# A change to a kernel

A Trainium2 kernel in raw Bass. Each change is traced through the code before it is run; then its result is given, and at the end why.

## The inputs

From the reference program:

~~~python
D_MODEL = 1024
BATCH = 1
SEQ = 1024
DEPTH = 1
PLE_DIM = 256
D_MIX = D_MODEL
GLA_WIDTH = D_MIX // 2
GDN_WIDTH = D_MIX - GLA_WIDTH
GLA_HEADS = 4
GLA_DV = GLA_WIDTH // GLA_HEADS
GLA_DK = GLA_DV // 2
GLA_GATE_RANK = 16
GLA_GATE_NORM = 16.0
GDN_HEADS = 4
GDN_DK = GDN_WIDTH // GDN_HEADS
GDN_DV = GDN_WIDTH // GDN_HEADS
GDN_QKV = 2 * GDN_HEADS * GDN_DK + GDN_HEADS * GDN_DV
CONV_WIDTH = 4
CHUNK = 64
N_EXPERTS = 32
TOP_K = 4
D_FF = D_MODEL
SWIGLU_LIMIT = 7.0
SWIGLU_ALPHA = 1.702
MOE_BLOCK = 128
EPS = 1e-6
IN_SPLITS = (GLA_HEADS * GLA_DK, GLA_HEADS * GLA_DK, GLA_WIDTH, GLA_WIDTH, GLA_GATE_RANK,
             GDN_QKV, GDN_WIDTH, GDN_HEADS, GDN_HEADS)
D_IN = 2 * GLA_HEADS * GLA_DK + 2 * GLA_WIDTH + GLA_GATE_RANK + GDN_QKV + GDN_WIDTH + 2 * GDN_HEADS
kernel_name = 'hybrid_gla_gdn_moe_ple_block'
_drawn_inputs = setup_inputs
def setup_inputs(seed: int = 0) -> dict:
    key = jax.random.key(seed)
    ks = jax.random.split(key, 24)
    f32 = jnp.float32
    def nrm(k, shape, scale):
        return jax.random.normal(k, shape, f32) * scale
    def gain(k, shape):
        return 1.0 + 0.02 * jax.random.normal(k, shape, f32)
    dt = jnp.exp(jax.random.uniform(ks[9], (DEPTH, GDN_HEADS), f32, math.log(1e-3), math.log(1e-1)))
    return {
        'x': nrm(ks[0], (BATCH, SEQ, D_MODEL), 1.0),
        'p': nrm(ks[1], (DEPTH, BATCH, SEQ, PLE_DIM), 1.0),
        'g_mix': gain(ks[2], (DEPTH, D_MODEL)),
        'w_in': nrm(ks[3], (DEPTH, D_MODEL, D_IN), D_MODEL ** -0.5),
        'w_gla_gate': nrm(ks[4], (DEPTH, GLA_GATE_RANK, GLA_HEADS * GLA_DK), GLA_GATE_RANK ** -0.5),
        'b_gla_gate': nrm(ks[5], (DEPTH, GLA_HEADS * GLA_DK), 0.1),
        'g_gla_out': gain(ks[6], (DEPTH, GLA_DV)),
        'w_conv': nrm(ks[7], (DEPTH, CONV_WIDTH, GDN_QKV), CONV_WIDTH ** -0.5),
        'gdn_a_log': jnp.log(jax.random.uniform(ks[8], (DEPTH, GDN_HEADS), f32, 1.0, 16.0)),
        'gdn_dt_bias': dt + jnp.log(-jnp.expm1(-dt)),
        'g_gdn_out': gain(ks[10], (DEPTH, GDN_DV)),
        'w_out': nrm(ks[11], (DEPTH, D_MIX, D_MODEL), D_MIX ** -0.5),
        'g_moe': gain(ks[12], (DEPTH, D_MODEL)),
        'w_router': nrm(ks[13], (DEPTH, D_MODEL, N_EXPERTS), D_MODEL ** -0.5),
        'b_router': nrm(ks[14], (DEPTH, N_EXPERTS), 0.01),
        'w_gate_up': nrm(ks[15], (DEPTH, N_EXPERTS, D_MODEL, 2 * D_FF), D_MODEL ** -0.5),
        'b_gate_up': nrm(ks[16], (DEPTH, N_EXPERTS, 2 * D_FF), 0.01),
        'w_down': nrm(ks[17], (DEPTH, N_EXPERTS, D_FF, D_MODEL), D_FF ** -0.5),
        'b_down': nrm(ks[18], (DEPTH, N_EXPERTS, D_MODEL), 0.01),
        'g_ple_in': gain(ks[19], (DEPTH, D_MODEL)),
        'w_ple_gate': nrm(ks[20], (DEPTH, D_MODEL, D_MODEL), D_MODEL ** -0.5),
        'w_ple_proj': nrm(ks[21], (DEPTH, PLE_DIM, D_MODEL), PLE_DIM ** -0.5),
        'g_ple_post': gain(ks[22], (DEPTH, D_MODEL)),
        'g_final': gain(ks[23], (D_MODEL,)),
    }
def setup_inputs(seed=0):
    import zlib
    import numpy as np
    out = dict(_drawn_inputs(seed))
    spreads = {}
    factors = {'b_gate_up': 8.0,
     'b_down': 8.0,
     'g_ple_in': 21.683,
     'g_ple_post': 21.101,
     'g_final': 8.476}
    for name, (base, spread) in spreads.items():
        noise = np.random.default_rng([zlib.crc32(name.encode()), seed]).standard_normal(out[name].shape)
        drawn = base * np.exp(spread * noise) if base else spread * noise
        out[name] = jnp.asarray(drawn.astype(out[name].dtype))
    for name, factor in factors.items():
        out[name] = (out[name] * factor).astype(out[name].dtype)
    return out
~~~

## The kernel

This version passes the check below. Parts that the changes do not touch are left out, as marked.

~~~python
from contextlib import ExitStack, contextmanager
import numpy as np
import concourse.bass as bass
from concourse import mybir
F32 = mybir.dt.float32
F32R = mybir.dt.float32r
BF16 = mybir.dt.bfloat16
I32 = mybir.dt.int32
U32 = mybir.dt.uint32
ALU = mybir.AluOpType
ACT = mybir.ActivationFunctionType
AX = mybir.AxisListType
P = 128
T, D = 1024, 1024
NT, KT = T // P, D // P
# ... lines 16 to 18 left out
GK = 64
PLE = 256
E, TOPK, FF = 32, 4, 1024
EPS = 1e-6
HALF = 512
C_GQK, C_GV, C_GR, C_GLR, C_QKV, C_DZ, C_DAB = 0, 512, 1024, 1536, 1552, 3088, 3600
NQKV = 12
TAPS = 4
CAP = 192
ROUNDS = -(-T // CAP)
Y_FIRST, Y_ROUND = (E + 1) * CAP, E * CAP
PASSES = ((192, 2), (182, 1), (174, 1), (168, 1), (158, 1), (152, 2), (146, 3), (142, 2), (134, 6), (128, 3), (124, 2),
          (120, 2), (116, 2), (112, 2), (108, 2))
NARROW = sum(ranks for columns, ranks in PASSES if columns > P)
SQ = 32
QUARTERS = P // SQ
PIECE = D // QUARTERS
BLOCKS, BLOCKS_NARROW = CAP // SQ, P // SQ
LEVELS = 6
K_ID, K_TRI, K_CHUNK, K_HALF, K_STRICT, K_ONES, K_LEVEL = 0, 128, 256, 384, 640, 768, 896
K_IOTA = K_LEVEL + LEVELS * P
K_TOK = K_IOTA + CAP
K_E = K_TOK + 2 * NT
K_SPARE = K_E + E
K_BLOCK = K_SPARE + E
K_QUARTER = K_BLOCK + P // 32
K_FOLD = K_QUARTER + 1
K_END = K_FOLD + P
R_MIX, R_PLE, R_BG, R_GLA, R_GDN, R_CONV = 0, 8, 16, 18, 19, 20
R_END = R_CONV + TAPS * NQKV
def constants():
# ... lines 50 to 59 left out
    for l in range(LEVELS):
        m = 1 << l
        block = (i[:, None] // (2 * m)) == (i[None, :] // (2 * m))
# ... lines 63 to 76 left out
    def sem(name):
        sems.append(nc.alloc_semaphore(name=f"{stage}_{name}"))
        return sems[-1]
# ... lines 80 to 84 left out
Y, GN, BETA, BN, EBN, KDS, BKE, SP, AB = range(9)
def keep_running(pe, bank, source, times):
    for _ in range(times):
        pe.matmul(bank, source[:, 0:P], source[:, P:P + HALF], start=True, stop=True)
def project(nc, g, sem):
# ... lines 90 to 96 left out
    with ExitStack() as ph:
        def sb(name, shape, dt=F32):
            return ph.enter_context(nc.sbuf_tensor(name, shape, dt))
# ... lines 100 to 103 left out
        across = sb("project_across", [P, 2, HALF])
# ... lines 105 to 107 left out
        ps = ph.enter_context(nc.psum_tensor("project_psum", [P, 8, HALF], F32))
# ... lines 109 to 112 left out
        turned, n_hi_done, norm_ready, par_turned, par_ready = (sem(n) for n in ("x_turned", "norm_hi", "norm_ready", "par_turned", "par_ready"))
# ... lines 114 to 124 left out
        ident = g.k[:, K_ID:K_ID + P]
# ... lines 126 to 135 left out
        rows = [work[:, i, 0:HALF] for i in range(2)]
# ... lines 137 to 140 left out
        block = ph.enter_context(nc.Block())
        @block.sync
        def _(sp):
# ... lines 144 to 175 left out
        def _(pool):
            pool.memset(g.gqkT[:, 0, 0:P + HALF], 0.0).then_inc(blank, 1)
            for n, u in enumerate(BACK):
                i, h = UNITS[u]
                kind, j = KINDS[i]
                if kind == "gv":
                    pool.wait_ge(gv_kept, n + 1)
                    dst = g.gv_dram
                else:
                    pool.wait_ge(gate_kept, n - 2 * NH + 1)
                    dst = g.gates_dram[0 if kind == "gr" else 1]
                with nc.allow_non_contiguous_dma(reason="the 128 columns of one head"):
                    pool.dma_start(dst.rearrange("(t p) d -> p t d", p=P)[:, 4 * h:4 * h + 4, j * P:(j + 1) * P],
                                   rows[n % 2].rearrange("p (t c) -> p t c", t=4)).then_inc(rows_out[n % 2], 16)
            for s in rows_out:
                pool.wait_ge(s, 16 * len(BACK) // 2)
        @block.tensor
        def _(pe):
# ... lines 194 to 280 left out
        def _(act):
# ... lines 282 to 366 left out
            for u, (i, h) in enumerate(UNITS):
# ... lines 368 to 371 left out
                if kind == "gqk":
                    act.activation(g.gqkT[:, j, cols], src, ACT.Copy,
                                   scale=GK ** -0.5 if j < 2 else 1.0).then_inc(emptied, 1)
# ... lines 375 to 417 left out
        def _(dve):
# ... lines 419 to 428 left out
            def scale(t):
# ... lines 430 to 530 left out
def w_in_pieces(w_in):
    first = {"gqk": C_GQK, "qkv": C_QKV, "gv": C_GV, "gr": C_GR, "dz": C_DZ}
# ... lines 533 to 535 left out
    return np.ascontiguousarray(np.concatenate(cols, axis=1).reshape(KT, P, -1, P).transpose(2, 1, 0, 3).reshape(-1, P, D))
def gla(nc, g, sem):
    STEPS = [("diag", p) for p in range(2)] + [(l, p) for l in range(LEVELS) for p in range(2)]
    with ExitStack() as ph:
        def sb(name, shape, dt=F32):
            return ph.enter_context(nc.sbuf_tensor(name, shape, dt))
# ... lines 542 to 549 left out
        S = sb("gla_states", [P, 2, NC, P])
# ... lines 551 to 554 left out
        ps = ph.enter_context(nc.psum_tensor("gla_psum", [P, 8, HALF], F32))
# ... lines 556 to 563 left out
        ident = g.k[:, K_ID:K_ID + P]
        block = ph.enter_context(nc.Block())
# ... lines 566 to 575 left out
        def _(sp):
            sp.dma_start(g.gv[:], g.gv_dram.rearrange("(t p) d -> p t d", p=P)).then_inc(gv_in, 16)
            for t in range(NT):
                if t >= 2:
                    sp.wait_ge(normed, NH * (t - 1))
                sp.dma_start(gate[:, t % 2, :], g.gates_dram[0].rearrange("(t p) d -> t p d", p=P)[t]).then_inc(gate_in[t % 2], 16)
        @block.gpsimd
        def _(pool):
            def k_distance(n):
                level, p = STEPS[n]
                if n >= 4:
                    pool.wait_ge(q_done, n - 3)
                    pool.wait_ge(k_done, n - 3)
                pool.tensor_tensor(halves(dist[:, n % 2, :], level)[0], middle(level, p), halves(b[:, p, :], level)[0], ALU.subtract).then_inc(k_dist, 1)
            k_distance(2)
            pool.memset(A[:], 0.0).then_inc(zeroed, 1)
            k_distance(3)
            for n in range(2, len(STEPS)):
                level, p = STEPS[n]
                pool.wait_ge(decay_done, n - 1)
                if n >= 4:
                    pool.wait_ge(score_done, 2 * (n - 1))
                else:
                    pool.wait_ge(blanked, 2 * (n - 1))
                pool.tensor_tensor(halves(K[:, n % 2, :], level)[0], halves(g.gqkT[:, 2 + p, :], level)[0], halves(dist[:, n % 2, :], level)[0],
                                   ALU.mult).then_inc(k_done, 1)
                if n + 2 < len(STEPS):
                    k_distance(n + 2)
            pool.memset(qe[:], 0.0).then_inc(rest_zeroed, 1)
            pool.memset(S[:, :, 0, :], 0.0).then_inc(rest_zeroed, 1)
        @block.tensor
        def _(pe):
# ... lines 608 to 683 left out
        def _(act):
# ... lines 685 to 722 left out
        def _(dve):
# ... lines 724 to 796 left out
def delta(nc, g, sem):
    with ExitStack() as ph:
        def sb(name, shape, dt=F32):
            return ph.enter_context(nc.sbuf_tensor("dn_" + name, shape, dt))
# ... lines 801 to 811 left out
        S = sb("state", [P, 2, G])
        stat = sb("stat", [P, 2, NT, NH])
        first_root = sb("first_root", [P, 1])
        ps = ph.enter_context(nc.psum_tensor("dn_psum", [P, 8, HALF], F32))
        wT = E_
        half_rows = [slice(C * r, C * (r + 1)) for r in range(2)]
        ident, tri = g.k[:, K_ID:K_ID + P], g.k[:, K_TRI:K_TRI + P]
        def heads(ap):
            return ap.rearrange("p (h c) -> p h c", h=NH)
        def narrow(ap):
# ... lines 822 to 848 left out
        block = ph.enter_context(nc.Block())
        @block.sync
        def _(sp):
            sp.wait_ge(w_kept, 2 * NT)
            for t in range(NT):
                if t >= 2:
                    sp.wait_ge(normed, NH * (t - 1))
                for rows, other in (half_rows, half_rows[::-1]):
                    sp.dma_start(tmp[rows, NORM_GATE[t % 2], :], g.gates_dram[1].rearrange("(t p) d -> t p d", p=P)[t][other]).then_inc(gate_in[t % 2], 16)
        @block.gpsimd
        def _(pool):
# ... lines 860 to 892 left out
        def _(pe):
# ... lines 894 to 1033 left out
        def _(act):
# ... lines 1035 to 1040 left out
            for t in range(NT):
# ... lines 1042 to 1044 left out
                for h in range(NH):
                    act.activation(bk[:, t, h * P:(h + 1) * P], ps[:, KN, h * P:(h + 1) * P], ACT.Copy,
                                   scale=small[:, BKE, t, h:h + 1]).then_inc(nat_done, 1)
                    act.activation(g.qkvT[:, NH + h, t * P:(t + 1) * P], ps[:, KN, h * P:(h + 1) * P], ACT.Copy,
                                   scale=small[:, KDS, t, h:h + 1]).then_inc(nat_done, 1)
# ... lines 1050 to 1052 left out
                for h in range(NH):
                    act.activation(g.qkvT[:, 2 * NH + h, t * P:(t + 1) * P], ps[:, VN, h * P:(h + 1) * P], ACT.Copy,
                                   scale=small[:, BETA, t, h:h + 1]).then_inc(v_done, 1)
# ... lines 1056 to 1069 left out
            for t in range(NT):
                act.wait_ge(sol_done, 2 * t + 1)
                for r in range(2):
                    act.copy(wT[:, t, :].rearrange("p (h r c) -> p h r c", h=NH, r=2)[:, :, r, :], narrow(ps[:, w_bank(t) + r, 0:H])).then_inc(w_kept, 1)
            act.activation(first_root[:], g.eps[:, 0:1], ACT.Sqrt)
            def keep_out(t):
                act.wait_ge(o_turned, t + 1)
                for r, other in enumerate(half_rows[::-1]):
                    act.activation(g.mixB[:, :, t * P + other.start:t * P + other.stop], narrow(ps[:, 6 + r, 0:H]), ACT.Copy,
                                   scale=g.par[:, R_GDN:R_GDN + 1]).then_inc(o_kept, 1)
            for t in range(NT):
# ... lines 1081 to 1085 left out
                act.activation(stat[:, 1, t, :], stat[:, 0, t, :], ACT.Sqrt, scale=1.0 / P, bias=g.eps[:, 0:1]).then_inc(roots, 1)
# ... lines 1087 to 1090 left out
        def _(dve):
            def scale(t):
# ... lines 1093 to 1097 left out
            for t in range(NT):
# ... lines 1099 to 1115 left out
                for rows in half_rows:
                    dve.tensor_tensor(narrow(LT[rows, t, :]), heads(ps[rows, KK[t % 2], :])[:, :, rows], heads(tmp[rows, 4, :])[:, :, rows], ALU.mult).then_inc(prod, 1)
# ... lines 1118 to 1160 left out
def route(nc, g, sem):
    with ExitStack() as ph:
        def sb(name, shape, dt=F32):
            return ph.enter_context(nc.sbuf_tensor("rt_" + name, shape, dt))
# ... lines 1165 to 1171 left out
        rows = xnT[:, 0:4]
# ... lines 1173 to 1185 left out
        ps = ph.enter_context(nc.psum_tensor("rt_psum", [P, 8, HALF], F32))
        ident = g.k[:, K_ID:K_ID + P]
        w_out_in = [sem(f"w_out_in{i}") for i in range(KT // 2)]
        w_in_s, bc_in, rows_in = sem("router_in"), sem("broadcasts_in"), sem("bias_rows_in")
# ... lines 1190 to 1192 left out
        proj, summed, squared, rooted, inv_done, normed = (sem(n) for n in ("projected", "summed", "squared", "rooted", "inverse", "normed"))
        turned, kept, logits, logit_sb, top_done, index_done, index_f, hot_done, chosen_done = (sem(n) for n in (
            "turned", "kept", "logits", "logit_kept", "top", "top_index", "top_index_f", "hot", "chosen"))
# ... lines 1196 to 1201 stand in the diff
        def _(sp):
            for i, s in enumerate(w_out_in):
                sp.dma_start(w_out[:, 2 * i:2 * i + 2, :], g.w_out.rearrange("a (k p) n -> p (a k) n", p=P)[:, 2 * i:2 * i + 2, :]).then_inc(s, 16)
            for t in range(2):
                sp.dma_start(xt[:, t], g.x.rearrange("(t p) d -> t p d", p=P)[t]).then_inc(x_in[t], 16)
            sp.dma_start(w_router[:], g.w_router.rearrange("a (k p) n -> p (a k) n", p=P)).then_inc(w_in_s, 16)
            sp.dma_start(gain[:], g.g_moe.rearrange("a d -> (a d)").partition_broadcast(P)).then_inc(bc_in, 16)
            sp.dma_start(b_router[:], g.b_router.rearrange("a d -> (a d)").partition_broadcast(P)).then_inc(bc_in, 16)
            sp.dma_start(rows[:, 0:4], g.b_gate_up.rearrange("a e (j c) -> (a e j) c", c=P).rearrange("(q r) c -> r q c", r=P)).then_inc(rows_in, 16)
            sp.dma_start(down_rows, g.b_down.rearrange("a e n -> (a e) n")).then_inc(rows_in, 16)
            for i in range(7):
                sp.dma_start(ring_slot(g, i).rearrange("p (k n) -> p k n", k=KT), weight_source(g, 0, i)).then_inc(g.w_in_ring[i], 16)
            for t in range(NT):
                if t >= 2:
                    sp.wait_ge(summed, t - 1)
                    sp.dma_start(xt[:, t % 2], g.x.rearrange("(t p) d -> t p d", p=P)[t]).then_inc(x_in[t % 2], 16)
                if t >= 1:
                    sp.wait_ge(normed, t)
                    sp.dma_start(g.xn_dram.rearrange("(t p) d -> t p d", p=P)[t - 1], xn[:, (t - 1) % 2]).then_inc(xn_out[(t - 1) % 2], 16)
            sp.wait_ge(squared, NT)
            sp.wait_ge(b_turned, 1)
            sp.dma_start(ring_slot(g, 7).rearrange("p (k n) -> p k n", k=KT), weight_source(g, 0, 7)).then_inc(g.w_in_ring[7], 16)
            sp.wait_ge(normed, NT)
# ... lines 1225 to 1230 stand in the diff
                pe.wait_ge(rows_in, 32)
                for q in range(4):
                    pe.transpose(ps[:, 6, q * P:(q + 1) * P], rows[:, q], ident)
                for j in range(KT):
                    mm = pe.transpose(ps[:, 7, j * E:(j + 1) * E], down_rows.rearrange("e (c j) -> e j c", j=KT)[:, j], ident[0:E, 0:E])
                mm.then_inc(b_turned, 1)
            def project_tile(t):
                if t >= 2:
                    pe.wait_ge(summed, t - 1)
                for k in range(KT):
# ... lines 1241 to 1243 left out
                    for half in range(2):
                        mm = pe.matmul(ps[:, 2 * (t % 2) + half, :], mix, w_out[:, k, half * HALF:(half + 1) * HALF],
# ... lines 1246 to 1296 left out
        def _(act):
            def keep_turned(t):
                for q in range(2):
                    act.wait_ge(turned, 2 * t + q + 1)
                    if t >= 1:
                        act.wait_ge(parts, t)
                    act.copy(xnT[:, 4 * q:4 * q + 4, :], ps[:, 4 + q, :].rearrange("p (k c) -> p k c", k=4)).then_inc(kept, 1)
            def root(t):
                act.wait_ge(summed, t + 1)
                if t >= 1:
                    act.wait_ge(squared, t)
                act.activation(scratch, g.h[:, t, :], ACT.Square, accum_out=stat[:, 0, t:t + 1]).then_inc(squared, 1)
                act.wait_ge(squared, t + 1)
                act.activation(stat[:, 1, t:t + 1], stat[:, 0, t:t + 1], ACT.Sqrt, scale=1.0 / D, bias=g.eps[:, 0:1]).then_inc(rooted, 1)
            root(0)
            root(1)
            for t in range(NT):
                keep_turned(t)
                act.wait_ge(parts, t + 1)
                if t >= 1:
                    act.wait_ge(logits, t)
                act.copy(parts_T[:], ps[:, 4, 0:P]).then_inc(parts_kept, 1)
                if t + 2 < NT:
                    root(t + 2)
            for t in range(NT):
                act.wait_ge(neg_done, t + 1)
                act.activation(top[:, t, 0:TOPK], top[:, t, 0:TOPK], ACT.Exp, bias=neg[:, t, 0:1], accum_out=neg[:, t, 1:2]).then_inc(exp_done, 1)
        @block.vector
        def _(dve):
            for n, col in enumerate((K_STRICT, K_ONES)):
                dve.tensor_copy(sums_by[:, n, :], g.k[:, col:col + P]).then_inc(sums_ready, 1)
            for rows_of in groups:
                dve.tensor_copy(stack[rows_of, :], ident[rows_of, rows_of]).then_inc(stacked, 1)
            dve.wait_ge(bc_in, 32)
            iota_e = g.k[:, K_E:K_E + E]
            def norm(t):
                dve.wait_ge(proj, t + 1)
                dve.wait_ge(x_in[t % 2], 16 * (t // 2 + 1))
                dve.tensor_tensor(g.h[:, t, :], ps[:, 2 * (t % 2):2 * (t % 2) + 2, :].rearrange("p a c -> p (a c)"), xt[:, t % 2],
                                  ALU.add).then_inc(summed, 1)
# ... lines 1337 to 1392 left out
def weight_pieces(w_gate_up, w_down):
    gu = w_gate_up[0].reshape(E, P, KT, 2, 4, 256).transpose(0, 4, 3, 1, 2, 5).reshape(E, 8, P, KT * 256)
    down = w_down[0].reshape(E, 4, 2, P, P, KT).transpose(0, 1, 3, 2, 5, 4).reshape(E, 4, P, 2 * D)
    return np.ascontiguousarray(gu), np.ascontiguousarray(down)
class Experts:
    GATE_UP = [(0, 1), (2, 3)]
    DOWN = [(4, 0), (4, CAP), (5, 0), (5, CAP), (6, 0), (6, CAP), (7, P), (7, P + CAP)]
    SPARE, LIST = 6, 7
    def __init__(self, nc, g, sem, ph):
        self.nc, self.g = nc, g
        def sb(name, shape, dt=F32):
            return ph.enter_context(nc.sbuf_tensor("ex_" + name, shape, dt))
        self.xT = sb("xT", [P, KT, CAP])
        self.hT = sb("hT", [P, FF // P, CAP])
        self.yT = sb("yT", [P, KT, CAP])
        self.step = sb("step", [P, 2, NT, E])
        self.weigh = sb("weigh", [P, NT, TOPK, E])
        self.rows = sb("rows", [P, BLOCKS, PIECE])
        self.y = sb("y", [P, BLOCKS, PIECE])
# ... lines 1412 to 1415 left out
        self.spare = sb("spare", [P, E])
        self.late = sb("late", [P, E])
        self.base = sb("base", [P, E])
# ... lines 1419 to 1427 stand in the diff
        self.up = sb("up", [P, 2, 2, CAP])
        self.sig = sb("sig", [P, 2, 2, CAP])
        self.ps = ph.enter_context(nc.psum_tensor("ex_psum", [P, 8, HALF], F32))
        self.marked = sem("marked")
        self.list_summed = sem("list_summed")
        self.listed = sem("listed")
        self.spread, self.folded = sem("list_spread"), sem("list_folded")
        self.rows_in = sem("rows_in")
        self.x_turned, self.y_turned = sem("x_turned"), sem("y_turned")
        self.gu_done = sem("gate_up_done")
        self.gu_kept = sem("gate_up_kept")
        self.sig_done = sem("sigmoid")
        self.act_step = sem("activation_steps")
        self.h_done = sem("hT")
# ... lines 1442 to 1448 stand in the diff
        self.order_step, self.order_ready = sem("order_steps"), sem("order_ready")
        self.slot_step, self.slot_prod, self.slot_done = sem("slot_steps"), sem("slot_products"), sem("slots")
        self.share_inv, self.share_done = sem("share_inverse"), sem("shares")
        self.filled = sem("round_rows_filled")
        self.ident = g.k[:, K_ID:K_ID + P]
    def dve_find(self, dve, x, e):
        dve.wait_ge(self.list_summed, x)
        dve.tensor_tensor(self.mark[:], self.g.k[:, K_IOTA:K_IOTA + CAP].unsqueeze(1).to_broadcast([P, NT, CAP]),
                          self.g.place[:, :, bass.ds(e, 1)].to_broadcast([P, NT, CAP]), ALU.is_equal).then_inc(self.marked, 1)
    def rows_total(self, x, narrow):
        if narrow:
            return 16 * BLOCKS_NARROW * x + 16 * (BLOCKS_NARROW + NARROW * (BLOCKS - BLOCKS_NARROW))
        return 16 * BLOCKS * x + 16 * BLOCKS
    def rows_total_late(self, n):
        return 16 * BLOCKS * n + self.rows_total(E, True) + 16 * BLOCKS
    def gather(self, pool, x, narrow=False):
        pool.wait_ge(self.listed, x + 1)
        pool.wait_ge(self.x_turned, x).then_inc(self.rows_free, 1)
# ... lines 1467 to 1472 stand in the diff
        pe.wait_ge(self.yT_kept, kept)
# ... lines 1474 to 1480 stand in the diff
        dve.wait_ge(self.folded, x)
        block = self.g.k[:, K_BLOCK:K_BLOCK + BLOCKS_NARROW]
        dve.tensor_tensor(self.spread_a[:], block.unsqueeze(1).to_broadcast([P, 2, BLOCKS_NARROW]),
                          self.ps[:, self.LIST, 0:2].unsqueeze(2).to_broadcast([P, 2, BLOCKS_NARROW]), ALU.mult).then_inc(self.spread, 2 if narrow else 1)
        if not narrow:
            n, more = CAP - P, BLOCKS - BLOCKS_NARROW
            dve.tensor_tensor(self.spread_b[:], block[0:n, 0:more].unsqueeze(1).to_broadcast([n, 2, more]),
                              self.ps[0:n, self.LIST, 2:4].unsqueeze(2).to_broadcast([n, 2, more]), ALU.mult).then_inc(self.spread, 1)
    def pe_fold(self, pe, x, narrow=False):
# ... lines 1490 to 1498 stand in the diff
        if landed is not None:
            dve.wait_ge(self.rows_in, landed)
        quarter = self.g.k[:, K_QUARTER:K_QUARTER + 1]
        with self.nc.allow_low_precision(reason="token numbers, summed in float32"):
            n = BLOCKS_NARROW if narrow else BLOCKS
# ... lines 1504 to 1513 stand in the diff
        dve.scalar_tensor_tensor(out=self.key[:, 1:E], in0=self.tally[:, 1:E], scalar=float(E), in1=numbers[:, 1:E],
                                 op0=ALU.mult, op1=ALU.add).then_inc(step, 1)
        dve.memset(self.key[:, 0:1], float(2 * T * E)).then_inc(step, 1)
        dve.wait_ge(step, 3)
        dve.tensor_tensor(self.pairs[:], down(self.key[:]), across(self.key[:]), ALU.is_gt).then_inc(step, 1)
# ... lines 1519 to 1521 left out
        dve.tensor_scalar(self.base[:], self.rank[:], 1.0, float(CAP), ALU.add, ALU.mult).then_inc(step, 1)
        dve.tensor_tensor(self.pairs[:], down(self.rank[:]), across(numbers), ALU.is_equal).then_inc(step, 1)
        dve.wait_ge(step, 7)
        dve.memset(self.order[:, E:E + 1], E).then_inc(step, 1)
        with self.nc.allow_low_precision(reason="whole numbers below 2**24, summed in float32"):
# ... lines 1527 to 1533 stand in the diff
            dve.wait_ge(step, 12)
            dve.tensor_scalar(self.key[:], self.spare[:], -1.0, float(CAP), ALU.mult, ALU.add).then_inc(step, 1)
            dve.wait_ge(step, 13)
            dve.tensor_tensor(self.step[:, 0], g.place[:, :, 0:E], every(self.key[:]), ALU.is_ge).then_inc(step, 1)
            dve.tensor_tensor(self.late[:], self.tally[:], self.key[:], ALU.is_gt).then_inc(step, 1)
            dve.wait_ge(step, 15)
            dve.tensor_tensor(self.step[:, 0], self.step[:, 0], every(self.spare[:]), ALU.mult).then_inc(step, 1)
# ... lines 1541 to 1546 left out
            dve.tensor_tensor(self.pairs[:], self.pairs[:], down(self.tally[:]), ALU.mult).then_inc(step, 1)
# ... lines 1548 to 1552 left out
    def dve_slots(self, dve):
# ... lines 1554 to 1556 left out
        for r in range(1, ROUNDS):
            dve.tensor_scalar(self.step[:, 1], place_of, float(r * CAP), float(Y_ROUND - CAP), ALU.is_ge, ALU.mult).then_inc(self.slot_step, 1)
# ... lines 1559 to 1561 left out
        for k in range(TOPK):
            dve.tensor_tensor(self.weigh[:, :, k, :], g.hot[:, :, k, :], self.step[:, 0], ALU.mult).then_inc(self.slot_prod, 1)
        dve.wait_ge(self.slot_prod, TOPK)
        with self.nc.allow_low_precision(reason="whole numbers below 2**24, summed in float32"):
# ... lines 1566 to 1569 left out
        dve.tensor_tensor(g.share[:], g.top[:, :, 0:TOPK], g.neg[:, :, 1:2].to_broadcast([P, NT, TOPK]), ALU.mult).then_inc(self.share_done, 1)
    def dve_turn_x(self, dve, x, landed, after, narrow=False):
        n = BLOCKS_NARROW if narrow else BLOCKS
        dve.wait_ge(self.rows_in, landed)
        dve.wait_ge(self.gu_done, after)
        dve.transpose(self.xT[:, :, 0:n * SQ].rearrange("p j (b s) -> p j b s", s=SQ),
                      self.rows[:, 0:n, :].rearrange("p b (r j) -> p j b r", r=SQ)).then_inc(self.x_turned, 1)
    def pe_gate_up(self, pe, m, turned, c, width):
        gate_bank, up_bank = self.GATE_UP[c % 2]
        if c == 0:
            pe.wait_ge(self.x_turned, turned)
        pe.wait_ge(self.gu_kept, 16 * m + 4 * c + 4)
        for half, bank in ((0, gate_bank), (1, up_bank)):
# ... lines 1583 to 1590 left out
    def dve_gate_up(self, dve, m, e, c):
# ... lines 1592 to 1594 left out
        for i in range(2):
            bias = self.g.b_gu[:, bass.ds(e, 1), 2 * c + i:2 * c + i + 1].rearrange("p a b -> p (a b)")
            dve.tensor_scalar(gate[:, i], self.ps[:, gate_bank, i * CAP:(i + 1) * CAP], bias, 7.0, ALU.add, ALU.min).then_inc(self.gu_kept, 1)
        dve.wait_ge(self.gu_done, 8 * m + 2 * c + 2)
        for i in range(2):
            bias = self.g.b_gu[:, bass.ds(e, 1), 8 + 2 * c + i:8 + 2 * c + i + 1].rearrange("p a b -> p (a b)")
            dve.tensor_scalar(up[:, i], self.ps[:, up_bank, i * CAP:(i + 1) * CAP], bias, -7.0, ALU.add, ALU.max).then_inc(self.gu_kept, 1)
        dve.wait_ge(self.gu_kept, 16 * m + 4 * c + 4 + 8)
# ... lines 1603 to 1609 left out
    def act_sigmoid(self, act, m, c):
        act.wait_ge(self.gu_kept, 16 * m + 4 * c + 2 + 8)
        act.wait_ge(self.act_step, 8 * m + 2 * c + 2)
        act.activation(self.sig[:, c % 2], self.gate[:, c % 2], ACT.Sigmoid, scale=1.702).then_inc(self.sig_done, 1)
    def pe_down(self, pe, m, c, width):
        w = ring_slot(self.g, 8 + c).rearrange("p (k j q) -> p k j q", k=2, j=KT)
        pe.wait_ge(self.g.w_in_ring[8 + c], 16 * m + 16)
        if c == 0:
            pe.wait_ge(self.yT_kept, 8 * m + 4)
            pe.wait_ge(self.listed, m + 2)
# ... lines 1620 to 1626 left out
    def act_down(self, act, m, e):
        act.wait_ge(self.dn_done, 4 * m + 4)
        act.wait_ge(self.y_turned, m + 1)
        for j in (6, 7, 0, 1, 2, 3, 4, 5):
            bank, first = self.DOWN[j]
            bias = self.g.b_dn[:, bass.ds(e, 1), j:j + 1].rearrange("p a b -> p (a b)")
            act.activation(self.yT[:, j, :], self.ps[:, bank, first:first + CAP], ACT.Identity, bias=bias).then_inc(self.yT_kept, 1)
    def dve_turn_y(self, dve, y, narrow=False):
        n = BLOCKS_NARROW if narrow else BLOCKS
        dve.wait_ge(self.yT_kept, 8 * y + 4)
        dve.wait_ge(self.y_out, 16 * QUARTERS * y + 16)
        dve.transpose(self.y[:, 0:n, :].rearrange("p b (r j) -> p b j r", r=SQ),
                      self.yT[:, :, 0:n * SQ].rearrange("p j (b s) -> p b j s", s=SQ)).then_inc(self.y_turned, 1)
    def store(self, sp, y, region, narrow=False):
        n = BLOCKS_NARROW if narrow else BLOCKS
        sp.wait_ge(self.y_turned, y + 1)
        for a in range(QUARTERS):
            sp.dma_start(region[0:n * SQ, a * PIECE:(a + 1) * PIECE].rearrange("(b s) r -> s b r", s=SQ),
                         self.y[a * SQ:(a + 1) * SQ, 0:n, :]).then_inc(self.y_out, 16)
def experts(nc, g, sem):
    with ExitStack() as ph:
        x = Experts(nc, g, sem, ph)
        block = ph.enter_context(nc.Block())
        def rows(region):
            return g.y_dram.rearrange("(r n) d -> r n d", n=CAP)[bass.ds(region, 1)].rearrange("a n d -> (a n) d")
        def load(sp, e, i):
            pieces, at = (g.w_gate_up, i) if i < 8 else (g.w_down, i - 8)
            src = pieces[bass.ds(e, 1), at].rearrange("a p n -> (a p) n").rearrange("p (k n) -> p k n", k=slot_tiles(i))
            sp.dma_start(ring_slot(g, i).rearrange("p (k n) -> p k n", k=slot_tiles(i)), src).then_inc(g.w_in_ring[i], 16)
        def overflow(eng, body, start=None, end=None):
            most = eng.value_load(g.count[0:1, E:E + 1], min_val=0, max_val=T)
            with eng.If(most > CAP):
                n_reg = eng.alloc_register("n_" + str(eng.engine).split(".")[-1])
                eng.reg_mov(n_reg, 0)
                with eng.Fori(1, ROUNDS) as r:
                    if start is not None:
                        start(r)
                    with eng.Fori(0, E) as e:
                        count = eng.value_load(x.sorted_count[0:1, bass.ds(e, 1)], min_val=0, max_val=T)
                        with eng.If(count > r * CAP):
                            n = eng.snap(n_reg, min_val=0, max_val=E * ROUNDS)
                            body(n, r, e)
                            eng.reg_add(n_reg, n_reg, 1)
                if end is not None:
                    end()
        @block.sync
        def _(sp):
            sp.wait_ge(x.rows_in, x.rows_total(0, False))
            for i in range(8, 12):
                load(sp, 0, i)
            sp.wait_ge(x.y_zero, 1)
            unused = g.y_dram[(NARROW + 1) * CAP:Y_FIRST, :].rearrange("(r n) d -> n r d", n=CAP)[P:CAP]
            blank = x.y[0:CAP - P, 0:QUARTERS, :].rearrange("p b r -> p (b r)")
            sp.dma_start(unused, blank.unsqueeze(1).to_broadcast([CAP - P, E - NARROW, D])).then_inc(x.y_out, 16)
            sp.wait_ge(x.order_ready, 1)
            for first, end in ((0, NARROW + 1), (NARROW + 1, E - 1)):
                with sp.Fori(first, end) as e:
                    following = x.expert_at(sp, e + 1)
                    for i in range(12):
# ... lines 1686 to 1690 left out
                        if i == 7:
                            x.store(sp, e, rows(e), narrow=first > NARROW)
# ... lines 1693 to 1705 left out
            for y in range(E - 1, E + 1):
                x.store(sp, y, rows(y), narrow=True)
            def body(n, r, e):
# ... lines 1709 to 1713 left out
                sp.wait_ge(x.y_out, 16 * QUARTERS * n + 16 * QUARTERS * (E + 2) + 16).then_inc(x.pass_stored, 1)
            def fill(r):
                into = g.y_dram[Y_FIRST:, :].rearrange("(r n p) d -> r p n d", r=ROUNDS - 1, p=P)[bass.ds(r - 1, 1)]
                sp.dma_start(into.rearrange("a p n d -> (a p) n d"),
                             x.y[:, 0:QUARTERS, :].rearrange("p b r -> p (b r)").unsqueeze(1).to_broadcast([P, Y_ROUND // P, D])).then_inc(x.filled, 16)
                sp.wait_ge(x.filled, 16 * r).then_inc(x.fill_seen, 1)
            overflow(sp, body, fill, load_embedding)
            sp.wait_ge(x.y_out, 16 * QUARTERS * (E + 1) + 16)
        @block.gpsimd
# ... lines 1723 to 1729 stand in the diff
                x.gather(pool, e + 1, narrow=True)
            def body(n, r, e):
                x.gather(pool, n + E + 1)
                pool.wait_ge(x.rows_in, x.rows_total_late(n))
            overflow(pool, body)
            pool.wait_ge(x.rows_in, x.rows_total(E, True))
# ... lines 1736 to 1742 stand in the diff
            def one_pass(e, width, narrow_x):
                for c in range(4):
                    x.pe_gate_up(pe, e, e + 1, c, width)
                    if c == 0:
                        x.pe_list(pe, e + 1, 8 * e + 4, narrow_x)
                    if c == 1:
# ... lines 1749 to 1751 left out
            def passes(first, end, columns):
                cuts = sorted({first, end} | {c for c in (NARROW - 1,) if first < c < end})
                for lo, hi in zip(cuts, cuts[1:]):
                    if hi == lo + 1:
                        one_pass(lo, columns, lo + 1 >= NARROW)
                    else:
                        with pe.Fori(lo, hi) as e:
                            one_pass(e, columns, lo + 1 >= NARROW)
            first = 0
            for columns, ranks in PASSES:
                passes(first, first + ranks, columns)
                first += ranks
            def body(n, r, e):
# ... lines 1765 to 1767 left out
                for c in range(4):
                    x.pe_gate_up(pe, m, n + E + 2, c, CAP)
                for c in range(4):
                    x.pe_down(pe, m, c, CAP)
# ... lines 1772 to 1777 stand in the diff
                for c in range(4):
                    x.act_sigmoid(act, e, c)
                x.act_down(act, e, expert)
            def body(n, r, e):
                m = n + E
                for c in range(4):
                    x.act_sigmoid(act, m, c)
                expert = x.expert_at(act, e)
                x.act_down(act, m, expert)
            overflow(act, body)
# ... lines 1788 to 1802 stand in the diff
                    x.dve_slots(dve)
                with dve.Fori(first, end) as e:
                    x.dve_find(dve, e + 1, x.expert_at(dve, e + 1, E))
                    expert = x.expert_at(dve, e)
                    for c in range(4):
                        x.dve_gate_up(dve, e, expert, c)
                        if c == 0:
                            x.dve_spread(dve, e + 1, narrow)
                        if c == 1:
                            x.dve_list(dve, e + 1, x.rows_total(e, first >= NARROW), narrow)
                        if c == 2:
                            x.dve_turn_y(dve, e, first - 1 >= NARROW)
                    x.dve_turn_x(dve, e + 1, x.rows_total(e + 1, narrow), 8 * e + 8, narrow)
            x.dve_turn_y(dve, E, narrow=True)
            def body(n, r, e):
                m = n + E
# ... lines 1819 to 1821 left out
                x.dve_list(dve, n + E + 1, x.rows_total_late(n) - 16 * BLOCKS)
                x.dve_turn_x(dve, n + E + 1, x.rows_total_late(n), 8 * m)
# ... lines 1824 to 1826 left out
            def shift(r):
                dve.wait_ge(x.filled, 16 * r)
                dve.tensor_scalar(g.place[:], g.place[:], -float(CAP), None, ALU.add).then_inc(x.shifted, 1)
                dve.wait_ge(x.shifted, r).then_inc(x.shift_seen, 1)
            overflow(dve, body, shift)
def split_product(pe, out, left_hi, left_lo, right_hi, right_lo, tiles, before=None):
# ... lines 1833 to 1839 left out
def finish(nc, g, sem):
    with ExitStack() as ph:
        def sb(name, shape, dt=F32):
            return ph.enter_context(nc.sbuf_tensor("fi_" + name, shape, dt))
        w_gate, w_proj, post, final = g.ple_weights
        w_hi, w_lo = sb("w_gate_hi", [P, KT, D], F32R), sb("w_gate_lo", [P, KT, D], F32R)
        y = [sb("rows", [P, TOPK, D]), g.ring_a[:, 0:2].rearrange("p s (k n) -> p (s k) n", n=D)]
# ... lines 1847 to 1855 left out
        ps = ph.enter_context(nc.psum_tensor("fi_psum", [P, 8, HALF], F32))
        ident = g.k[:, K_ID:K_ID + P]
        out_dram = g.out.rearrange("a (t p) d -> (a t) p d", p=P)
        y_in, out_s = [sem(f"rows_in{i}") for i in range(2)], [sem(f"out{i}") for i in range(2)]
        first_in = [sem(f"first_rows_in{k}") for k in range(TOPK)]
# ... lines 1861 to 1867 left out
        block = ph.enter_context(nc.Block())
# ... lines 1869 to 1871 left out
        def _(sp):
            for t in range(NT - 1):
                sp.wait_ge(o_done, t + 1)
                sp.dma_start(out_dram[t], normed[:, t % 2]).then_inc(out_s[t % 2], 16)
            for half in range(2):
                cols = slice(half * HALF, (half + 1) * HALF)
                sp.wait_ge(o_done, NT + half)
                sp.dma_start(out_dram[NT - 1][:, cols], normed[:, (NT - 1) % 2, cols]).then_inc(out_s[(NT - 1) % 2], 16)
            sp.wait_ge(out_s[0], 16 * NT // 2)
            sp.wait_ge(out_s[1], 16 * NT // 2 + 16)
        @block.gpsimd
        def _(pool):
            def gather_rows(source):
                for t in range(NT):
                    if t >= 2:
                        pool.wait_ge(mixed, TOPK * (t - 1))
                    if t == 1:
                        pool.wait_ge(w_lo_done, 4)
                    for k in range(TOPK):
                        pool.indirect_dma_start(out=y[t % 2][:, k, :], out_offset=None, in_=source,
                                                in_offset=bass.IndirectOffsetOnAxis(ap=g.slot[:, t, k:k + 1], axis=0)).then_inc(first_in[k] if t == 0 else y_in[t % 2], 16)
            most = pool.value_load(g.count[0:1, E:E + 1], min_val=0, max_val=T)
            with pool.If(most <= CAP):
                gather_rows(g.y_dram[0:Y_FIRST, :])
            with pool.Else():
                gather_rows(g.y_dram)
            for k in range(TOPK):
                pool.wait_ge(first_in[k], 16)
            pool.wait_ge(y_in[0], 16 * TOPK * (NT // 2 - 1))
            pool.wait_ge(y_in[1], 16 * TOPK * NT // 2)
        @block.tensor
        def _(pe):
# ... lines 1904 to 1910 left out
            def turn(t):
# ... lines 1912 to 1953 left out
        def _(act):
# ... lines 1955 to 1970 left out
            def sigmoid(t):
                act.wait_ge(gated, t + 1)
                act.wait_ge(inv, t + 1)
                products = ps[:, 2 * (t % 2):2 * (t % 2) + 2, :].rearrange("p a c -> p (a c)")
# ... lines 1975 to 2008 left out
            for half in range(2):
# ... lines 2010 to 2013 left out
                products = ps[:, 2 * (last % 2) + half, :]
# ... lines 2015 to 2024 left out
        def _(dve):
# ... lines 2026 to 2121 left out
def program(nc, arrays, out):
# ... lines 2123 to 2135 left out
    g.xn_dram = nc.dram_tensor("xn_dram", (T, D), F32).ap()
    g.y_dram = nc.dram_tensor("y_dram", (Y_FIRST + (ROUNDS - 1) * Y_ROUND, D), F32).ap()
    with ExitStack() as ctx:
        def sb(name, shape, dt=F32):
            return ctx.enter_context(nc.sbuf_tensor(name, shape, dt))
# ... lines 2141 to 2146 left out
        with ExitStack() as mixed:
            with ExitStack() as mixers:
                g.dab = mixers.enter_context(nc.sbuf_tensor("dab", [P, NT, 8], F32))
                g.small = mixers.enter_context(nc.sbuf_tensor("head_small", [P, 9, NT, NH], F32))
# ... lines 2151 to 2153 left out
                with ExitStack() as gl:
# ... lines 2155 to 2158 left out
                    g.gv = gl.enter_context(nc.sbuf_tensor("gv", [P, NT, HALF], F32))
# ... lines 2160 to 2170 left out
            g.place = sb("place", [P, NT, E + 1])
            g.top = sb("top", [P, NT, 8])
            g.neg = sb("neg", [P, NT, 2])
# ... lines 2174 to 2179 stand in the diff
            g.hot = routed.enter_context(nc.sbuf_tensor("hot", [P, NT, TOPK, E], F32))
            g.ring_b = routed.enter_context(nc.sbuf_tensor("weight_ring_b", [P, 12 - RING_A, 2 * D], F32))
            with stage_signals(nc, "route") as sem:
# ... lines 2183 to 2206 left out
~~~

## The check

Each version is built for the chip and then run in the instruction-level simulator with its race detector on. The run must end, and the outputs must be finite and agree with the reference within bounds. A version can fail by a data race, a semaphore race, a deadlock, NaN or inf, wrong values, a read of memory that it has not written, or a refusal by the build. The simulator fills memory that was never written with NaN and refuses most reads of bytes that still belong to an earlier tile.

## Change 1, to the kernel above

~~~diff
--- before.py
+++ after.py
@@ -1196,6 +1196,7 @@
         places, spot_done, place_done, neg_done, exp_done, list_done = (sem(n) for n in (
             "places", "spot", "place_kept", "neg_top", "exp_top", "dummy_place"))
         totals, total_done = sem("totals"), sem("counts")
+        list_constants = sem("list_constants_ready")
         parts, parts_kept, stacked = sem("logit_parts"), sem("logit_parts_kept"), sem("identity_stack_ready")
         block = ph.enter_context(nc.Block())
         @block.sync
@@ -1225,6 +1226,11 @@
             sp.dma_start(g.xn_dram.rearrange("(t p) d -> t p d", p=P)[NT - 1], xn[:, (NT - 1) % 2]).then_inc(xn_out[(NT - 1) % 2], 16)
             for s in xn_out:
                 sp.wait_ge(s, 16 * NT // 2)
+        @block.gpsimd
+        def _(pool):
+            pool.tensor_copy(g.fold[:], g.k[:, K_FOLD:K_FOLD + P]).then_inc(list_constants, 1)
+            pool.tensor_copy(g.token[:], g.k[:, K_TOK:K_TOK + 2 * NT]).then_inc(list_constants, 1)
+            pool.wait_ge(list_constants, 2)
         @block.tensor
         def _(pe):
             def turn_biases():
@@ -1419,9 +1425,7 @@
         self.order = sb("order", [P, E + 1], I32)
         self.sorted_count = sb("sorted_count", [P, E], I32)
         self.mark = sb("mark", [P, NT, CAP], BF16)
-        self.token = sb("token", [P, 2 * NT], BF16)
         self.list = sb("list", [P, BLOCKS], U32)
-        self.fold = sb("fold", [P, P], BF16)
         self.spread_a = sb("spread_a", [P, 2, BLOCKS_NARROW], BF16)
         self.spread_b = sb("spread_b", [CAP - P, 2, BLOCKS - BLOCKS_NARROW], BF16)
         self.gate = sb("gate", [P, 2, 2, CAP])
@@ -1442,7 +1446,8 @@
         self.dn_done = sem("down_done")
         self.yT_kept = sem("yT_kept")
         self.y_out = sem("y_out")
-        self.ready, self.y_zero = sem("ready"), sem("y_zero")
+        self.y_zero = sem("y_zero")
+        self.first_rows = [sem(f"first_rows_in{b}") for b in range(BLOCKS)]
         self.rows_free, self.pass_stored, self.fill_seen, self.shift_seen = (
             sem(n) for n in ("gather_rows_free", "pass_stored", "fill_seen", "shift_seen"))
         self.shifted = sem("places_shifted")
@@ -1467,6 +1472,18 @@
         for b in range(BLOCKS_NARROW if narrow else BLOCKS):
             pool.indirect_dma_start(out=self.rows[:, b, :], out_offset=None, in_=self.g.xn_dram.rearrange("t (a n) -> (t a) n", a=QUARTERS),
                                     in_offset=bass.IndirectOffsetOnAxis(ap=self.list[:, b:b + 1], axis=0)).then_inc(self.rows_in, 16)
+    def first_gather(self, pool):
+        pool.wait_ge(self.listed, 1).then_inc(self.rows_free, 1)
+        for b in range(BLOCKS):
+            pool.indirect_dma_start(out=self.rows[:, b, :], out_offset=None, in_=self.g.xn_dram.rearrange("t (a n) -> (t a) n", a=QUARTERS),
+                                    in_offset=bass.IndirectOffsetOnAxis(ap=self.list[:, b:b + 1], axis=0)).then_inc(self.first_rows[b], 16)
+    def dve_first_turns(self, dve):
+        for b in range(BLOCKS):
+            landed = dve.wait_ge(self.first_rows[b], 16)
+            if b == BLOCKS - 1:
+                landed.then_inc(self.rows_in, 16 * BLOCKS)
+            turn = dve.transpose(self.xT[:, :, b * SQ:(b + 1) * SQ], self.rows[:, b, :].rearrange("p (r j) -> p j r", r=SQ))
+        turn.then_inc(self.x_turned, 1)
     def pe_list(self, pe, x, kept, narrow=False):
         pe.wait_ge(self.marked, x + 1)
         pe.wait_ge(self.spread, 2 * x)
@@ -1474,7 +1491,7 @@
         for width, lo, at in ((P, 0, 0),) if narrow else ((P, 0, 0), (CAP - P, P, 2)):
             for t in range(NT):
                 mm = pe.matmul(self.ps[0:width, self.LIST, at:at + 2], self.mark[:, t, lo:lo + width],
-                               self.token[:, 2 * t:2 * t + 2], start=(t == 0), stop=(t == NT - 1))
+                               self.g.token[:, 2 * t:2 * t + 2], start=(t == 0), stop=(t == NT - 1))
         mm.then_inc(self.list_summed, 1)
     def dve_spread(self, dve, x, narrow=False):
         dve.wait_ge(self.list_summed, x + 1)
@@ -1490,9 +1507,9 @@
         pe.wait_ge(self.spread, 2 * x + 2)
         pe.wait_ge(self.listed, x)
         for v in range(2):
-            mm = pe.matmul(self.ps[:, self.LIST, 8:8 + BLOCKS_NARROW], self.fold[:], self.spread_a[:, v], start=(v == 0), stop=(v == 1))
+            mm = pe.matmul(self.ps[:, self.LIST, 8:8 + BLOCKS_NARROW], self.g.fold[:], self.spread_a[:, v], start=(v == 0), stop=(v == 1))
         for v in range(0 if narrow else 2):
-            mm = pe.matmul(self.ps[:, self.LIST, 8 + BLOCKS_NARROW:8 + BLOCKS], self.fold[0:CAP - P, :], self.spread_b[:, v], start=(v == 0), stop=(v == 1))
+            mm = pe.matmul(self.ps[:, self.LIST, 8 + BLOCKS_NARROW:8 + BLOCKS], self.g.fold[0:CAP - P, :], self.spread_b[:, v], start=(v == 0), stop=(v == 1))
         mm.then_inc(self.folded, 1)
     def dve_list(self, dve, x, landed, narrow=False):
         dve.wait_ge(self.folded, x + 1)
@@ -1504,10 +1521,9 @@
             dve.tensor_scalar(self.list[:, 0:n], self.ps[:, self.LIST, 8:8 + n], quarter, None, ALU.add).then_inc(self.listed, 1)
     def dve_order(self, dve):
         g, step = self.g, self.order_step
-        numbers, spare_at = g.k[:, K_E:K_E + E], g.k[:, K_SPARE:K_SPARE + E]
+        numbers = g.k[:, K_E:K_E + E]
         down = lambda a: a.unsqueeze(1).to_broadcast([P, E, E])
         across = lambda a: a.unsqueeze(2).to_broadcast([P, E, E])
-        every = lambda a: a.unsqueeze(1).to_broadcast([P, NT, E])
         products = self.weigh[:].rearrange("p t k e -> p (t k) e")
         dve.tensor_copy(self.tally[:], g.count[:, 0:E]).then_inc(step, 1)
         dve.wait_ge(step, 1)
@@ -1527,7 +1543,15 @@
             dve.tensor_tensor(products, self.pairs[:], down(numbers), ALU.mult).then_inc(step, 1)
             dve.wait_ge(step, 9)
             dve.tensor_reduce(self.order[:, 0:E], products, AX.X, ALU.add).then_inc(step, 1)
-            dve.wait_ge(step, 10)
+        dve.wait_ge(step, 10)
+    def dve_fit(self, dve):
+        g, step = self.g, self.order_step
+        spare_at = g.k[:, K_SPARE:K_SPARE + E]
+        down = lambda a: a.unsqueeze(1).to_broadcast([P, E, E])
+        across = lambda a: a.unsqueeze(2).to_broadcast([P, E, E])
+        every = lambda a: a.unsqueeze(1).to_broadcast([P, NT, E])
+        products = self.weigh[:].rearrange("p t k e -> p (t k) e")
+        with self.nc.allow_low_precision(reason="whole numbers below 2**24, summed in float32"):
             dve.tensor_tensor(products, self.pairs[:], across(spare_at), ALU.mult).then_inc(step, 1)
             dve.wait_ge(step, 11)
             dve.tensor_reduce(self.spare[:], products.rearrange("p r e -> p e r"), AX.X, ALU.add).then_inc(step, 1)
@@ -1723,7 +1747,7 @@
         def _(pool):
             pool.memset(x.y[:], 0.0).then_inc(x.y_zero, 1)
             pool.memset(x.yT[:], 0.0).then_inc(x.yT_kept, 4)
-            x.gather(pool, 0)
+            x.first_gather(pool)
             with pool.Fori(0, NARROW - 1) as e:
                 x.gather(pool, e + 1)
             with pool.Fori(NARROW - 1, E) as e:
@@ -1736,7 +1760,6 @@
         @block.tensor
         def _(pe):
             keep_running(pe, x.ps[:, x.SPARE, :], g.k, 1)
-            pe.wait_ge(x.ready, 2)
             x.pe_list(pe, 0, 4)
             x.pe_fold(pe, 0)
             keep_running(pe, x.ps[:, x.SPARE, :], g.k, 8)
@@ -1772,6 +1795,8 @@
             overflow(pe, body)
         @block.scalar
         def _(act):
+            act.activation(x.ps[:, 0:6, :].rearrange("p b (a c) -> p (b a) c", c=P), x.ident.unsqueeze(1).to_broadcast([P, 6 * HALF // P, P]),
+                           ACT.Copy, scale=0.0).then_inc(x.gu_kept, 4)
             act.wait_ge(x.order_ready, 1)
             with act.Fori(0, E) as e:
                 expert = x.expert_at(act, e)
@@ -1788,15 +1813,13 @@
         @block.vector
         def _(dve):
             dve.memset(x.list[:], 0).then_inc(x.act_step, 2)
-            dve.tensor_copy(x.fold[:], g.k[:, K_FOLD:K_FOLD + P]).then_inc(x.ready, 1)
-            dve.tensor_copy(x.token[:], g.k[:, K_TOK:K_TOK + 2 * NT]).then_inc(x.ready, 1)
             x.dve_find(dve, 0, 0)
             x.dve_spread(dve, 0)
             x.dve_list(dve, 0, None)
             dve.memset(x.ps[:, x.LIST, P:P + 2 * CAP], 0.0).then_inc(x.gu_kept, 4)
-            dve.memset(x.ps[:, 0:6, :], 0.0).then_inc(x.gu_kept, 4)
-            x.dve_turn_x(dve, 0, x.rows_total(0, False), 0)
             x.dve_order(dve)
+            x.dve_first_turns(dve)
+            x.dve_fit(dve)
             for first, end in ((0, NARROW - 1), (NARROW - 1, NARROW), (NARROW, NARROW + 1), (NARROW + 1, E)):
                 narrow = first + 1 >= NARROW
                 if first == NARROW - 1:
@@ -2174,6 +2197,8 @@
             g.slot = sb("slot", [P, NT, TOPK], U32)
             g.share = sb("share", [P, NT, TOPK])
             g.count = sb("count", [P, E + 1], I32)
+            g.token = sb("token_numbers", [P, 2 * NT], BF16)
+            g.fold = sb("fold_blocks", [P, P], BF16)
             g.b_gu = sb("bias_gate_up", [P, E, 2 * FF // P])
             g.b_dn = sb("bias_down", [P, E, D // P])
             routed = ctx.enter_context(ExitStack())
~~~

### Trace

1. The hunks, in order.
- route: new semaphore `list_constants`; a new gpsimd block copies `K_FOLD` into `g.fold` and `K_TOK` into `g.token`, then waits for 2.
- Experts init: local `token` and `fold` go; `ready` goes; six semaphores `first_rows[b]` appear (BLOCKS = 192/32 = 6).
- `first_gather` and `dve_first_turns` added: `self.rows`, `self.xT`, `rows_in`, `rows_free`, `x_turned`.
- `pe_list` and `pe_fold` read `self.g.token` and `self.g.fold`.
- `dve_order` is split after step 10; the rest becomes `dve_fit`.
- Pool calls `first_gather`; PE drops `wait_ge(x.ready, 2)`.
- ACT zeroes PSUM banks 0-5 and adds 4 to `gu_kept`; DVE loses its memset of those banks, the two copies and the first `dve_turn_x`.
- program: `g.token` and `g.fold` are allocated beside `g.count`.

2. Who writes the new constants before PE reads them? `pool.tensor_copy(g.fold[:], g.k[:, K_FOLD:K_FOLD + P])` is SBUF to SBUF, fp32 to BF16, with no PSUM operand, so GpSimd may run it. Pool waits for both increments before its block ends. The readers are in a later block, reached the same way as `g.place` and `g.hot`, which route's engines write. The shapes [128,128] and [128,16] equal those of the removed tiles, and K_TOK has 2*NT = 16 columns. `g.k` is already read in route through `K_STRICT` and `K_E`; the load of `g.k` itself is left out. Space grows by 256 + 32 bytes outside experts, and the total cannot be formed.

3. Does the removed `ready` leave a waiter? The only printed wait on it was PE's, and that line goes too. `pe_list(0)` still waits for `marked` >= 1, so `mark` is written before PE reads it.

4. `first_gather` against the old `gather(pool, 0)`. It waits `listed` >= 1 and raises `rows_free` by 1, as before; the dropped wait was `x_turned` >= 0. Each of six DMAs has its own semaphore reaching 16, which is the full count that means landed.

5. `dve_first_turns`, by hand.
- b = 0 waits `first_rows[0]` >= 16, reads `rows[:, 0, :]` as [128, 8, 32] and writes `xT[:, :, 0:32]`, also [128, 8, 32].
- b = 3 writes columns 96 to 128.
- b = 5 waits, adds 96 to `rows_in`, and writes 160 to 192.

All 192 columns are covered.

6. Can the 96 mix with later increments of `rows_in`? The waits for 96 are SP's `rows_total(0, False)` and `dve_list(1)`; the next DMAs on `rows_in` come from `gather(1)`, which waits `x_turned` >= 1. That follows the last turn, after the 96. The first five DMAs no longer touch `rows_in`, so 96 is met once, after all six waits on DVE. The totals at x = 1 (192) stay equal.

7. Only the last turn increments `x_turned`. Does that cover the five before it? The Trainium skill's page on the TensorE states that the DVE queue is strict FIFO, and its VectorE page describes the flush between ops. Each transpose writes different columns of `xT` and reads only `rows`, so none reads another's output. No failure found here.

8. The split of `dve_order`. `dve.wait_ge(step, 10)` still stands before `dve_fit` overwrites `products`, which the reduce into `order` read. `pairs` holds rank == number from before step 7, and `dve_first_turns` touches neither it nor `weigh`. The names `spare_at`, `down`, `across`, `every` and `products` are rebuilt; the left-out lines near 1541-1552 may use others, which cannot be seen. `order_ready` is raised in unseen lines; SP and ACT wait for it, and nothing DVE needs before it comes from SP's or ACT's later work.

9. ACT's new instruction. The output is 6 banks of 512 fp32 seen as [128, 24, 128]: 3072 elements, below the 4K PSUM limit of the ScalarE page. The input is the identity with a broadcast step 0, finite, times 0.0, so zeros. fp32 writes to PSUM are legal. DVE's concurrent memset is in bank 7 and PE's `keep_running` in bank 6, so those banks differ.

10. What orders PE's first gate and up matmuls after ACT's zeroing? The old code had two increments of 4, both on DVE: bank 7, then banks 0-5. PE's wait at m = 0, c = 0 is `pe.wait_ge(self.gu_kept, 16 * m + 4 * c + 4)`, which is 4. That alone was met by the first memset, but `x_turned` >= 1 came from a DVE instruction after the second memset, which supplied the order.

11. Now the increments come from two engines: DVE gives 4 after `dve.memset(x.ps[:, x.LIST, P:P + 2 * CAP], 0.0)`, ACT gives 4 after its zeroing. PE's wait for 4 can be met by DVE's alone. Does `x_turned` help? Its chain is DVE: `dve_list(0)`, the bank 7 memset, `dve_order`, the waits on `first_rows`, the transposes. None of the printed waits needs ACT. `first_rows` comes from Pool, which waits only `listed`; `yT_kept` >= 4 is Pool's memset; the weight ring comes from SP.

12. So DVE's 4 can pass PE while ACT still writes banks 0 and 1, the banks of `GATE_UP[0]`. PE would write a bank that ACT is writing; the PSUM page calls any such pair on one bank and quadrant a collision, and a zero landing late would wipe sums.

13. Does the wait at c = 1 close it? It asks for 8 and uses banks 2 and 3. DVE can supply 4 + 2 + 2 = 8 by emptying c = 0, still without ACT. So it can be met by either mix too. ACT's `act_sigmoid` at c = 0 follows its own zeroing in its queue, which is too late for PE's first matmuls.

14. How likely is it in time? ACT's instruction is its first, about 3072/1.2 ns, while DVE's path includes a list, an order and six gathers. In practice ACT finishes long before, and values would be right. Hence wrong values are not expected; what remains is the missing order that a checker of semaphores sees. Lines 1583-1590 of `pe_gate_up` are left out and might wait on something else, but the `gu_kept` wait printed stands before them.

15. Weighing. The gather split, the constants, the 96 and the operands all close. The open place is `gu_kept` >= 4, met by DVE's increment without ACT's, with a bank 0/1 overlap behind it. The wait comes before the matmul, so a semaphore race is forecast ahead of the data race. A pass remains possible if the checker goes by the increments that had arrived in the run.

Verdict before the run: it fails with a semaphore race (chance of passing: 27 in 100).

### Result

The version failed with a data race.

~~~text
PsumBankConflict: PSUM bank conflict (core 0): PE WRITE(ex_psum) and the earlier Activation WRITE(ex_psum) both use PSUM bank 0, partitions 0-31, and nothing orders them: the earlier instruction is Activation instruction #585 and engine PE is only synchronized with Activation instructions through #584.
Prior Instruction I-13510 : ACT Activation out=[dt.float32@ex_psum_set:[[4096, 128], [1, 3072]]] in=[dt.float32@constants_set:[[2069, 128], [0, 24], [1, 128]], 0, 0, 0] func=ActivationFunctionType.Copy  update:S[experts_gate_up_kept]+=4
Current Instruction I-9002 :  PE Matmult wait:S[expert_weights_in0]>=R[PE_tmp_8999] out=[dt.float32@ex_psum_set:[[4096, 128], [1, 192]]] in=[dt.float32@ex_xT_set:[[1536, 128], [1, 192]], dt.float32@weight_ring_a_set:[[14336, 128], [1, 128]]] start_tensor_calc=True stop_tensor_calc=False tile_size=(128, 128) tile_position=(0, 0) 
~~~

## Trying a fix

Steps 11 and 12 found it: PE's first gate matmul (I-9002) writes bank 0 with no order behind ACT's zeroing (I-13510), because DVE's 4 also satisfies `gu_kept` >= 4. DVE's increment must follow ACT's; one wait before its bank 7 memset supplies that.

~~~diff
--- before.py
+++ after.py
@@ -1817,4 +1817,5 @@
             x.dve_spread(dve, 0)
             x.dve_list(dve, 0, None)
+            dve.wait_ge(x.gu_kept, 4)
             dve.memset(x.ps[:, x.LIST, P:P + 2 * CAP], 0.0).then_inc(x.gu_kept, 4)
             x.dve_order(dve)
~~~

Before the memset only ACT can raise `gu_kept`, so 4 now means that banks 0 to 5 are zeroed. DVE's 4 is ordered after it, and the starting total stays 8, so later waits keep their meaning. ACT's zeroing waits for nothing printed, so no cycle arises. The remaining risk is a fault behind the first matmul, for instance in the six transposes that share one `x_turned` increment. Chance of passing: 84 in 100.

The patched version stopped with an error in the simulator.

~~~text
RuntimeError: Attempt to update semaphore #119 experts_rows_in in software dma but it must start at 0 and instead its value is 96
~~~

### A second try, on top of the first

The first fault is gone: the bank conflict no longer shows, and the run reaches a fault it hid. Pool's gathers, the software DMA, need `rows_in` at 0 on first use, as the Trainium skill's DMA page rules for a DMA semaphore. Change 1 moved the six opening DMAs to `first_rows` and let DVE's `landed.then_inc(self.rows_in, 16 * BLOCKS)` stand in for them. `gather(1)` waits for `x_turned` >= 1, which follows that increment, so it always meets 6 * 16 = 96. The repair must leave `rows_in` to DMAs alone: drop the increment, take 96 off both results of `rows_total`, on which `rows_total_late` builds, and let SP wait for the six `first_rows` directly. DVE has already waited for all six before `dve_list(1)`, whose wait becomes 0.

~~~diff
--- before.py
+++ after.py
@@ -1463,6 +1463,6 @@
     def rows_total(self, x, narrow):
         if narrow:
-            return 16 * BLOCKS_NARROW * x + 16 * (BLOCKS_NARROW + NARROW * (BLOCKS - BLOCKS_NARROW))
-        return 16 * BLOCKS * x + 16 * BLOCKS
+            return 16 * BLOCKS_NARROW * x + 16 * (BLOCKS_NARROW + NARROW * (BLOCKS - BLOCKS_NARROW) - BLOCKS)
+        return 16 * BLOCKS * x
     def rows_total_late(self, n):
         return 16 * BLOCKS * n + self.rows_total(E, True) + 16 * BLOCKS
@@ -1480,7 +1480,5 @@
     def dve_first_turns(self, dve):
         for b in range(BLOCKS):
-            landed = dve.wait_ge(self.first_rows[b], 16)
-            if b == BLOCKS - 1:
-                landed.then_inc(self.rows_in, 16 * BLOCKS)
+            dve.wait_ge(self.first_rows[b], 16)
             turn = dve.transpose(self.xT[:, :, b * SQ:(b + 1) * SQ], self.rows[:, b, :].rearrange("p (r j) -> p j r", r=SQ))
         turn.then_inc(self.x_turned, 1)
@@ -1696,5 +1694,6 @@
         @block.sync
         def _(sp):
-            sp.wait_ge(x.rows_in, x.rows_total(0, False))
+            for s in x.first_rows:
+                sp.wait_ge(s, 16)
             for i in range(8, 12):
                 load(sp, 0, i)
~~~

`rows_in` now starts at 0 and is raised only by Pool's gathers. Through x = 1 the total is 96, and every later total drops by the same 96, so printed waits agree with the DMAs issued. `gather(1)` follows `dve_list(1)` through `listed`, so the wait for 0 races with nothing. A left-out line with a literal count of `rows_in` would break this; a fault later in the experts could also still show. Chance of passing: 83 in 100.

The patched version passed the check.

The pass confirms both repairs together, in the simulator only; the patched version was not run on a chip. It cures both faults. DVE's bank 7 memset and the order after it now wait for ACT's zeroing, an overlap given up; the split gather and ACT's zeroing stay. SP's six waits on `first_rows` were not tested alone. The left-out literal of `rows_in` that the last forecast feared did not show. Whether the run took the branch of `overflow`, whose counts come from `rows_total_late`, is not printed.

## Why change 1 failed

PE and ACT writes to one bank and quadrant must be ordered; the rule comes from the first message and the PSUM page. In the passing kernel DVE zeroed banks 0 to 5 itself, and the `x_turned` increment from `dve_turn_x` came after it on the same in-order engine.

A semaphore that a software DMA raises must hold 0 at the first such DMA; the rule comes from the second message and the DMA page. Before the change `gather(pool, 0)` made the first increments of `rows_in` with its own DMAs, and no printed line of another engine raised it.

The PSUM page says that an overlap raises an error and that a colliding ACT write is mostly dropped; a zero that landed after the matmul without overlapping it would wipe sums. Whether the two would overlap on a chip was not tested.

The trace in hindsight. Steps 10 to 12 found the exact pair, banks and missing order. Step 15 went wrong: "The wait comes before the matmul, so a semaphore race is forecast ahead of the data race." The run reported the later bank conflict instead; why the wait drew no report, the message does not say. Step 12 already had an ACT write and a PE write of bank 0 with no path between, and that deserved first rank.

Step 6 names only the first five DMAs as leaving `rows_in`; all six use `first_rows`, and DVE adds the 96. The step checked who waits for that count, but not what a semaphore may hold when a DMA first raises it, so step 15's "the 96 and the operands all close" missed the second fault.

Step 7 cited the flush between DVE ops, which the VectorE page says is not a data-visibility fence, but its conclusion held: the patched version keeps the single `turn.then_inc` and passed.

In the patched version ACT and DVE still share `gu_kept`, but DVE's 4 is ordered after ACT's, so PE's wait for 4 counts ACT's increment.

To carry over. When a memset moves to another engine, check every consumer that was ordered by the old engine's later increments, and whether its threshold can be met without the new engine. If the threshold can be met without the new engine's increment, and no other path orders the consumer after the memset, treat the buffers behind the wait as unordered. When software DMAs move to other semaphores, do not let an engine's increment stand in for them ahead of the first software DMA that raises the old semaphore: it must hold 0 there.
